# A change to a kernel

A Trainium2 kernel in raw Bass. Each change is traced through the code before it is run; then its result is given, and at the end why.

## The inputs

From the reference program:

~~~python
D_MODEL = 1024
BATCH = 1
SEQ = 256
DEPTH = 2
CHUNK = 64
MIX_WIDTH = D_MODEL
N_MIXERS = 4
GROUP_WIDTH = MIX_WIDTH // N_MIXERS
POOL_WINDOWS = (2, 4, 8, 16)
POOL_GROUP = GROUP_WIDTH // len(POOL_WINDOWS)
SGU_HEADS = 4
SGU_BLOCK = 128
SGU_HEAD_DIM = GROUP_WIDTH // SGU_HEADS
LRU_BLOCKS = 4
LRU_BLOCK_DIM = GROUP_WIDTH // LRU_BLOCKS
CONV_WIDTH = 4
LRU_C = 8.0
HGRN_HEADS = 4
HGRN_HEAD_DIM = GROUP_WIDTH // HGRN_HEADS
N_IN_SLICES = 9
IN_WIDTH = N_IN_SLICES * GROUP_WIDTH
D_FF = 7 * D_MODEL // 2
N_EXPERTS = 8
TOP_K = 2
N_DENSE = (DEPTH + 1) // 2
N_MOE = DEPTH // 2
EPS = 1e-6
MIN_FORGET = 1e-30
kernel_name = 'hybrid_stream_block'
~~~

The reference program's inputs, by name, type and shape:

~~~text
x: float32 [1, 256, 1024]
c: float32 [1, 1024]
w_mod: float32 [2, 1024, 6144]
b_mod: float32 [2, 6144]
norm_mix: float32 [2, 1024]
norm_ffn: float32 [2, 1024]
norm_final: float32 [1024]
w_in: float32 [2, 1024, 2304]
w_out: float32 [2, 1024, 1024]
pool_w: float32 [2, 4, 64, 64]
pool_scale: float32 [2, 256]
pool_out_norm: float32 [2, 256]
sgu_ws: float32 [2, 4, 128, 128]
sgu_b: float32 [2, 4, 128]
sgu_out_norm: float32 [2, 256]
conv_w: float32 [2, 4, 256]
conv_b: float32 [2, 256]
lru_wa: float32 [2, 4, 64, 64]
lru_ba: float32 [2, 256]
lru_wx: float32 [2, 4, 64, 64]
lru_bx: float32 [2, 256]
lru_lambda: float32 [2, 256]
lru_out_norm: float32 [2, 256]
hgrn_gamma: float32 [2, 256]
hgrn_out_norm: float32 [2, 256]
ffn_w1: float32 [1, 1024, 3584]
ffn_w3: float32 [1, 1024, 3584]
ffn_w2: float32 [1, 3584, 1024]
router_w: float32 [1, 1024, 8]
router_b: float32 [1, 8]
moe_w1: float32 [1, 8, 1024, 3584]
moe_w3: float32 [1, 8, 1024, 3584]
moe_w2: float32 [1, 8, 3584, 1024]
~~~

## The kernel

This version passes the check below. Parts that the changes do not touch are left out, as marked.

~~~python
from contextlib import ExitStack
import concourse.bass as bass
from concourse import mybir
P = 128
D = 1024
KB = D // P
T = 256
TT = T // P
DEPTH = 2
G = 256
CB = G // P
HD = 64
NH = G // HD
WINDOWS = (2, 4, 8, 16)
CONV = 4
LRU_C = 8.0
DFF = 7 * D // 2
W = 512
NJ = DFF // W
HB = W // P
NE = 8
SLOTS = P
EPS = 1e-6
MIN_FORGET = 1e-30
C = 16
NC = T // C
CT_ = P // C
RING = 6
EDGE = P + 16
LN_FLOOR = 2.0 ** -60
F32 = mybir.dt.float32
F32R = mybir.dt.float32r
I32 = mybir.dt.int32
ALU = mybir.AluOpType
ACT = mybir.ActivationFunctionType
X = mybir.AxisListType.X
ROWS = {}
_at = 0
for _name, _n in (("norm_mix", KB), ("norm_ffn", KB), ("pool_scale", CB), ("pool_out", CB), ("sgu_out", CB),
                  ("conv_w", CONV * CB), ("conv_b", CB), ("lru_ba", CB), ("lru_bx", CB), ("lambda", CB),
                  ("lru_out", CB), ("hgrn_out", CB), ("gamma", DEPTH * CB),
                  ("b_sh1", KB), ("b_sc1", KB), ("b_sh2", KB), ("b_sc2", KB)):
    ROWS[_name] = (_at, _n)
    _at += _n
NROWS = _at
COLS = {n: i * G for i, n in enumerate(("pa", "pu", "pv", "px", "pg", "dq", "dfz", "di", "dg"))}
GROUPS = ("dfz", "di", "dq", "px", "pg", "pv", "dg", "pu", "pa")
WIN_ORDER = (3, 2, 1, 4, 0)
MOD_PARTS = ("sh1", "sc1", "sh2", "sc2", "g1", "g2")
MOD_COL = {"sh1": 0, "sc1": 1, "g1": 2, "sh2": 3, "sc2": 4, "g2": 5}
FFN_ORDER = ([("w1", 0), ("w3", 0)]
             + [x for j in range(1, NJ) for x in (("w1", j), ("w3", j), ("w2", j - 1))] + [("w2", NJ - 1)])
NCH = len(FFN_ORDER)
GATHER = 4
UNITS = 2 * NCH
HIGHS = 3
assert UNITS % HIGHS == 0
QUARTERS = [u for j in range(NJ + 1) for u in
            ([(w, j, 2 * i + hb) for i in range(2) for w in ("w1", "w3") for hb in range(2)] if j < NJ else [])
            + ([("w2", j - 1, hb) for hb in range(HB)] if j else [])]
QUARTER = {u: m for m, u in enumerate(QUARTERS)}
PAIR = 2
assert PAIR * NCH % RING == 0 and NE % PAIR == 0
GROUPS_OF = [(0, 1), (2, 3), (4, 5), (6,)]
WIDE = 2 * W
def _ups(J):
    halves = range(2) if len(GROUPS_OF[J]) == 2 else range(1)
    return [(w, J, h) for w in ("w1", "w3") for h in halves]
MOE_ORDER = []
for _J in range(len(GROUPS_OF)):
    MOE_ORDER += _ups(_J)
    if _J:
# ... lines 73 to 78 stand in the diff
class Steps:
    def __init__(self, sem, names):
        self.sem, self.names = sem, names
        self.count = 0
        self.index = {n: i + 1 for i, n in enumerate(names)}
    def at(self, name, rep=0):
        return rep * len(self.names) + self.index[name]
    def said(self, name):
        assert self.names[self.count % len(self.names)] == name, (self.names[self.count % len(self.names)], name)
        self.count += 1
N_ROW_LOADS = 17
STORES = 3
FIRST_CONSTS = 10
DVE_K = 6
MIX_CONSTS = 22
N_CONSTS = 81
CHAIN = CB * (NC - 1)
STEPS = {
    "pre_v":
        ("params neg abs min gm gd0 gd1 gs gr p0 p1 c1 lb0 lb1 lbo lbn ls lk0 lk1").split(),
    "pre_a":
        ("c gexp lexp lln").split(),
    "pre_t":
        ("c rows").split(),
    "mod_v":
        ("c0k0 c0k1 c0k2 c0k3 c0k4 c0k5 c0k6 c0k7 c1k0 c1k1 c1k2 c1k3 c1k4 c1k5 c1k6 c1k7").split(),
    "first_v":
        ("c0k0 c0k1 c0k2 c0k3 c0k4 c0k5 c1k0 c1k1 c1k2 c1k3 c1k4 c1k5").split(),
    "mod_t":
        ("sum").split(),
    "mod_e":
        ("add fin").split(),
    "gate_t":
        ("sum").split(),
    "gate_v":
        ("g0 g1").split(),
    "norm_v":
        ("rc0 xn0 rc1 xn1 h2 h3 h6 h7").split(),
    "norm_a":
        ("sq0 rt0 sq1 rt1 h0 h1 h4 h5").split(),
    "norm_t":
        ("t0 t1 t2 t3").split(),
    "mix_v":
        ("wst f0 f1 k0 k1 fa fb kc lf b0 b1 bk kd v vx0 vx1 vx2 vx3 vx4 vx5 vx6 vx7 cv00 cv01 cv02 xc0 "
         "cv10 cv11 cv12 xc1 qt a2 m m0 ix bb hs0 hs1 yc_raw sf0 sf1 mu vc0 vc1 rvr vn0 vn1 yb_raw rec_d "
         "od yd0 yd1 rec_c yc0 yc1 rec_b yb0 yb1 rec_a ya0 ya1").split(),
    "mix_a":
        ("sig lna lnb lnk eb ea kh q kt xp gate_c gv0 gv1 r0 r1 i0 i1 a0 a1 th0 th1 sm gate_d sqc sv0 sv1 "
         "rv gu pa sqd rtd rtc pd sqb rtb ps0 ps1 sqa rta").split(),
    "mix_t":
        ("dfz ws di dq kt px u0 u1 u2 u3 u4 u5 u6 u7 pg pv wa wx sc0 dg pu pa sc1 o z ssd ssc aband ssb "
         "apool ssa wout0 wout1 wout2 wout3").split(),
    "tri_d":
        ("d").split(),
    "tri_e":
        ("e").split(),
    "tri_q":
        ("q").split(),
    "chain_v":
        ("s").split(),
    "res_v":
        ("r0 r1 r2 r3 r4 r5 r6 r7").split(),
    "ffn_v":
        ("a0 a1").split(),
    "ffn_a":
        ("s0 s1").split(),
    "part_a":
        ("h0 h1 a0 a1 a2 a3 a4 a5 a6").split(),
    "part_v":
        ("h0 h1 a0 a1 a2 a3 a4 a5 a6").split(),
    "ffn_h":
        ("q").split(),
    "ffn_l":
        ("q").split(),
    "ffn_u":
        ("q").split(),
    "route_v":
        ("lgt lg max0 eq0 cand0 first0 pick0 lg2 max1 eq1 cand1 first1 pick1 sel diff ch1 ch0 one w1 w2 sw1 sw2 wt ch2 "
         "most most_i idle").split(),
    "route_a":
# ... lines 159 to 196 left out
def hybrid_stream_block(nc, a, out):
    ctx = ExitStack()
    with ctx:
# ... lines 200 to 211 left out
        xn = sb("xn", [P, TT, D])
        y_t = xn[:, :, :].rearrange("p t (b c) -> p (t b) c", c=T)
# ... lines 214 to 217 left out
        ident, ones, head_ones, triu, lower, before, iota_f = (consts[:, i, :] for i in range(7))
# ... lines 219 to 278 left out
        bank = [ctx.enter_context(nc.psum_tensor(f"bank{i}", [P, W], F32)) for i in range(8)]
# ... lines 280 to 298 left out
        gate_t, gate_v = steps("gate_t"), steps("gate_v")
# ... lines 300 to 366 left out
        number = {key: n for n, (key, _, _) in enumerate(chunks)}
# ... lines 368 to 416 left out
        def _(eng):
            for n, (key, src, _) in enumerate(chunks):
# ... lines 419 to 467 left out
        def _(eng):
# ... lines 469 to 488 left out
            made(eng.affine_select(out=ident, in_=ident, compare_op=ALU.is_equal, fill=0.0, base=0,
# ... lines 490 to 526 left out
            for g, win in enumerate(WINDOWS):
# ... lines 528 to 531 left out
                for m, n in ((band_a[:, g, :], EDGE), (band_b[:, g, :], P)):
# ... lines 533 to 536 left out
                    made(eng.tensor_tensor(m[:, 0:P], m[:, 0:P], ident, ALU.subtract))
# ... lines 538 to 553 left out
        def _(eng):
            mm = nc.tensor.matmul
            def row_sum_columns(l, part):
# ... lines 557 to 565 left out
                for k in range(KB):
                    ins = mm(b[:, n * KB + k:n * KB + k + 1], mod_acc[:, n % 2, k * P:(k + 1) * P], ones[:, 0:1],
                             start=not more, stop=True, skip_group_check=more)
                mark(ins.then_inc(mod_t.sem, 1), mod_t, "sum")
            def first_columns(n, half):
                key = ("mod", 0, MOD_PARTS[n], half)
                arrived(eng, key)
                for k in range(DVE_K, KB):
                    for i in range(KB // 2):
                        c = n * KB + half * KB // 2 + i
                        mm(mod_bank(0, n)[:, c:c + 1], wide(key)[:, k, i * P:(i + 1) * P], c_act[:, k:k + 1],
                           start=half == 0 and k == DVE_K and i == 0, stop=False, skip_group_check=True)
            def row_sum_wide(l, which, b):
# ... lines 579 to 581 left out
                for half in range(2):
                    ins = mm(b[half][:, :], ones, mod_acc[:, n % 2, half * W:(half + 1) * W], start=True, stop=True)
                mark(ins.then_inc(gate_t.sem, 1), gate_t, "sum")
            def turn_xn(q):
                for tt in range(TT):
                    eng.wait_ge(norm_v.sem, norm_v.at(f"xn{tt}", q))
                    for b in range(4):
                        for i in range(2):
                            ins = nc.tensor.transpose(bank[4 + b][:, i * T + tt * P:i * T + (tt + 1) * P],
                                                      xn[:, tt, (2 * b + i) * P:(2 * b + i + 1) * P], ident)
# ... lines 592 to 596 left out
            def mixers(l):
                free = {"px": (mix_a, "sig"), "pg": (mix_v, "v"), "pv": (mix_a, "q"), "dg": (mix_a, "xp"),
                        "pu": (mix_a, "gate_c"), "pa": (mix_a, "gv1")}
                def project(name):
# ... lines 601 to 607 left out
                    for i in range(2):
                        for k in range(KB):
                            if name == "dfz" and i == 0 and k % 2 == 0:
                                h_made(2 * l, k)
                            if name in ("di", "pv", "pa"):
                                ins = mm(b[:, i * G:(i + 1) * G], h_t[:, k, i * P:(i + 1) * P], w[:, k, off:off + G],
                                         start=k == 0, stop=k == KB - 1)
                            else:
                                ins = mm(b[:, i * T:(i + 1) * T], w[:, k, off + i * P:off + (i + 1) * P], h_t[:, k, :],
                                         start=k == 0, stop=k == KB - 1)
                    mark(ins.then_inc(mix_t.sem, 1), mix_t, name)
                def channel_sum(b, src, name):
                    for i in range(CB):
                        ins = mm(b[:, 0:T], ones, src[:, i * T:(i + 1) * T], start=i == 0, stop=i == CB - 1)
# ... lines 622 to 624 left out
                for h in range(NH):
                    ins = nc.tensor.transpose(bank[3][:, h * P:(h + 1) * P], ws_t[:, h, :], ident)
# ... lines 627 to 630 left out
                for tt in range(TT):
                    for i in range(CB):
                        ins = nc.tensor.transpose(bank[4][:, tt * G + i * P:tt * G + (i + 1) * P],
                                                  tmp[:, 4, i * T + tt * P:i * T + (tt + 1) * P], ident)
# ... lines 635 to 637 left out
                for n, (i, tt, q) in enumerate((i, tt, q) for i in range(CB) for tt in range(TT) for q in range(2)):
# ... lines 639 to 641 left out
                    ins = mm(b[q * HD:(q + 1) * HD, :], tmp[:, 5, tt * G + h * HD:tt * G + (h + 1) * HD],
# ... lines 643 to 649 left out
                for k, name in ((1, "wa"), (2, "wx")):
                    for i in range(CB):
                        ins = mm(bank[3 + k][:, i * T:(i + 1) * T], blocks[:, k, i, :], tmp[:, 7, i * T:(i + 1) * T],
                                 start=True, stop=True)
                    mark(ins.then_inc(mix_t.sem, 1), mix_t, name)
                def scores(i):
                    for r in range(C):
                        eng.wait_ge(tri_q.sem, tri_q.at("q", (l * CB + i) * C + r))
                        for tt in range(TT):
                            c0 = (tt * CB + i) * 2 * C
                            ins = mm(bank[6][:, c0 + r:c0 + 2 * C:C],
# ... lines 661 to 671 left out
                for tt in range(TT):
                    eng.wait_ge(mix_v.sem, mix_v.at(f"sf{tt}", l))
                    for h in range(NH):
                        q, i = h % 2, h // 2
                        mm(bank[3][q * HD:(q + 1) * HD, i * T + tt * P:i * T + (tt + 1) * P],
# ... lines 677 to 679 left out
                for h in range(NH):
                    q, i = h % 2, h // 2
                    for c in range(1, NC):
                        ins = mm(bank[3][q * HD:(q + 1) * HD, i * T + c * C:i * T + (c + 1) * C],
# ... lines 684 to 690 left out
                for tt in range(TT):
                    for i in range(CB):
                        mm(bank[4][:, i * T + tt * P:i * T + (tt + 1) * P], row_sel[:, i, :], sgu_bias[:, :],
                           start=tt == 0 and i == 0, stop=False, skip_group_check=True)
                for tt in range(TT):
                    for h in range(NH):
                        q, i = h % 2, h // 2
                        ins = mm(bank[4][q * HD:(q + 1) * HD, i * T + tt * P:i * T + (tt + 1) * P],
# ... lines 699 to 707 left out
                mark(mm(bank[7][:, :], head_ones, tmp[:, 2, :], start=True, stop=True).then_inc(mix_t.sem, 1),
# ... lines 709 to 711 left out
                channel_sum(bank[5], tmp[:, 8, :], "ssc")
                eng.wait_ge(mix_a.sem, mix_a.at("pa", l))
                eng.wait_ge(mix_v.sem, mix_v.at("sf1", l))
                eng.wait_ge(s_const, N_CONSTS)
                for g in range(NH):
                    q, i = g % 2, g // 2
                    mm(bank[6][q * HD:(q + 1) * HD, i * T:i * T + EDGE], tmp[:, 11, g * HD:(g + 1) * HD],
                       band_a[:, g, :], start=i == 0, stop=False, skip_group_check=True)
                    ins = mm(bank[6][q * HD:(q + 1) * HD, i * T + P:(i + 1) * T],
                             tmp[:, 11, G + g * HD:G + (g + 1) * HD], band_b[:, g, :],
                             start=False, stop=True, skip_group_check=True)
                mark(ins.then_inc(mix_t.sem, 1), mix_t, "aband")
                eng.wait_ge(mix_a.sem, mix_a.at("sqb", l))
                eng.wait_ge(mix_a.sem, mix_a.at("rtd", l))
                channel_sum(bank[7], tmp[:, 4, :], "ssb")
                eng.wait_ge(mix_a.sem, mix_a.at("pd", l))
                eng.wait_ge(mix_v.sem, mix_v.at("yb_raw", l))
                for i in range(CB):
                    ins = mm(bank[4][:, i * T:(i + 1) * T], blocks[:, 0, i, :], tmp[:, 6, i * T:(i + 1) * T],
                             start=True, stop=True)
                mark(ins.then_inc(mix_t.sem, 1), mix_t, "apool")
                eng.wait_ge(mix_a.sem, mix_a.at("rtb", l))
                row_sum_wide(l, 0, (bank[6], bank[7]))
                eng.wait_ge(mix_a.sem, mix_a.at("sqa", l))
                eng.wait_ge(mix_a.sem, mix_a.at("rtc", l))
                channel_sum(bank[5], tmp[:, 1, :], "ssa")
                for half in range(2):
                    arrived(eng, ("wout", l, half))
                for name in ("gate_d", "gu", "pa"):
                    eng.wait_ge(mix_a.sem, mix_a.at(name, l))
                eng.wait_ge(mix_v.sem, mix_v.at("od", l))
                for n, (name, g) in enumerate((("yc1", 2), ("yd1", 3), ("yb1", 1), ("ya1", 0))):
                    eng.wait_ge(mix_v.sem, mix_v.at(name, l))
                    for tt in range(TT):
                        for half in range(2):
                            for i in range(2 * g, 2 * g + 2):
                                ins = mm(bank[2 * tt + half][:, :], y_t[:, i, tt * P:(tt + 1) * P],
                                         wide(("wout", l, half))[:, i, :], start=n == 0 and i == 2 * g,
                                         stop=n == 3 and i == 2 * g + 1)
                            if n == 3:
                                mark(ins.then_inc(mix_t.sem, 1), mix_t, f"wout{2 * tt + half}")
                if l:
                    eng.wait_ge(res_v.sem, res_v.at("r2", 2 * l))
                    row_sum_wide(l, 1, (bank[0], bank[1]))
            def ffn():
                for m, (kind, j, hb) in enumerate(QUARTERS):
                    if m == 4:
                        row_sum_wide(0, 1, (bank[6], bank[7]))
                    eng.wait_ge(ffn_l.sem, ffn_l.at("q", m))
                    w_h, w_l = quarter_high(m), quarter(ring_low, QUARTERS[m])
                    if kind != "w2":
                        i = hb // 2
                        b = bank[i] if kind == "w1" else bank[2 + i]
                        if hb % 2 == 0 and j:
                            if kind == "w1":
                                eng.wait_ge(ffn_a.sem, ffn_a.at(f"s{i}", j - 1))
                            else:
                                eng.wait_ge(ffn_v.sem, ffn_v.at(f"a{i}", j - 1))
                        if kind == "w1" and hb == 0 and 3 <= j < 7:
                            eng.wait_ge(mod_e.sem, mod_e.at("fin", 4 + j - 3))
                        for k in range(KB):
                            if m == 0 and k % 4 == 0:
                                eng.wait_ge(part_v.sem, part_v.at(f"h{k // 4}"))
                            o = b[:, hb % 2 * T:(hb % 2 + 1) * T]
                            mm(o, w_h[:, k, :], h_high[:, k, :], start=k == 0, stop=False)
                            mm(o, w_l[:, k, :], h_high[:, k, :], start=False, stop=False)
                            ins = mm(o, w_h[:, k, :], h_low[:, k, :], start=False, stop=k == KB - 1)
                    else:
                        if hb == 0:
                            if j == 0:
                                eng.wait_ge(gate_v.sem, gate_v.at("g1", 1))
                            if 1 <= j < 5:
                                row_sum_columns(1, MOD_PARTS[j - 1])
                            eng.wait_ge(part_v.sem, part_v.at(f"a{j}"))
                        high = gated_high(j)[:, hb // 2, hb % 2 * T:(hb % 2 + 1) * T]
                        low_ = tmp_r[:, 2 + 2 * (j % 2) + hb // 2, hb % 2 * T:(hb % 2 + 1) * T]
                        for tt in range(TT):
                            for half in range(2):
                                o, c, t = bank[4 + 2 * tt + half][:, :], slice(half * W, (half + 1) * W), slice(tt * P, (tt + 1) * P)
                                mm(o, high[:, t], w_h[:, 0, c], start=j == 0 and hb == 0, stop=False)
# ... lines 792 to 797 stand in the diff
                    if k % 2 == 0:
                        h_made(3, k)
                    ins = mm(bank[2][0:NE, 0:T], router[:, k, :], h_t[:, k, :], start=k == 0, stop=k == KB - 1)
                mark(ins.then_inc(route_t.sem, 1), route_t, "rows")
                eng.wait_ge(route_v.sem, route_v.at("lgt", 0))
                for tt in range(TT):
# ... lines 804 to 809 stand in the diff
                ins = mm(bank[2][:, 64 + NE:64 + 2 * NE], before, route[:, 8, 1, :], start=False, stop=True)
                mark(ins.then_inc(route_t.sem, 1), route_t, "pos")
# ... lines 812 to 817 stand in the diff
                    for tt in range(TT):
                        ins = mm(b[:, k * P:(k + 1) * P], xn[:, tt, (first + k) * P:(first + k + 1) * P],
                                 dispatch[:, u, tt, :], start=tt == 0, stop=tt == TT - 1)
                mark(ins.then_inc(gather_t.sem, 1), gather_t, name)
            def experts(q):
                eng.wait_ge(disp_v.sem, disp_v.at("d1", q * NE))
                gather(bank[4], 0, 0, "g0")
                gather(bank[5], 0, 4, "g1")
                if q:
                    eng.wait_ge(slot_a.sem, slot_a.at("spread"))
                if q == 0:
                    for g in range(NE // PAIR):
                        for u in range(PAIR):
                            one_expert(q, g, u)
                else:
                    with eng.Fori(0, NE // PAIR) as g:
                        for u in range(PAIR):
                            one_expert(q, g, u)
                combine(combined(q, expert(q, 0, NE)))
            def one_expert(q, g, u):
                r = expert(q, g, u)
                old = combined(q, r)
                def three(out_, x_h, x_l, w_h, w_l, first, last):
                    mm(out_, x_h, w_h, start=first, stop=False)
                    mm(out_, x_h, w_l, start=False, stop=False)
                    return mm(out_, x_l, w_h, start=False, stop=last)
                def up(J, name, first):
                    n_j = len(GROUPS_OF[J])
                    cols = n_j * W
                    per = KB // 2 // n_j
                    for half in range(n_j):
                        if J == 0 and name == "w1":
                            eng.wait_ge(fill_v.sem, fill_v.at("lb" if half else "la", r))
                        i = MOE_ORDER.index((name, J, half))
                        w_l = moe_low(u, i).rearrange("p (k n) -> p k n", n=cols)
                        for part in range(2):
                            m = 2 * i + part
                            w_h = w_high[:, m % HIGHS, :].rearrange("p (k n) -> p k n", n=cols)
                            eng.wait_ge(low_made, unit_at(r, m))
                            for kk in range(per):
                                k = (2 * half + part) * per + kk
                                for jj in range(n_j):
                                    c = slice(jj * W, (jj + 1) * W)
                                    ins = three(bank[first + jj][:, :], x_high[:, u % 2, k, :], x_low[:, u % 2, k, :],
                                                w_h[:, kk, c], w_l[:, part * per + kk, c], k == 0, k == KB - 1)
                            ins.then_inc(unit_used, 1)
                def turn(j):
                    eng.wait_ge(moe_v.sem, moe_v.at(f"m{j}", r))
                    for hb in range(W // P):
                        ins = nc.tensor.transpose(bank[6 + j % 2][:, hb * P:(hb + 1) * P],
                                                  act_m[:, j % 2, hb * P:(hb + 1) * P], ident)
                    mark(ins.then_inc(moe_t.sem, 1), moe_t, f"t{j}")
                def down(j):
                    i = MOE_ORDER.index(("w2", j, 0))
                    eng.wait_ge(moe_v.sem, moe_v.at(f"al{j}", r))
                    w_l = moe_low(u, i).rearrange("p (b n) -> p b n", n=D)
                    for part in range(2):
                        m = 2 * i + part
                        w_h = w_high[:, m % HIGHS, :].rearrange("p (b n) -> p b n", n=D)
                        eng.wait_ge(low_made, unit_at(r, m))
                        for half in range(2):
                            c = slice(half * W, (half + 1) * W)
                            for bb in range(HB // 2):
                                hb = part * HB // 2 + bb
                                h = slice(hb * P, (hb + 1) * P)
                                ins = three(bank[4 + half][:, :], act_high[:, j % 2, h], act_low[:, j % 2, h],
                                            w_h[:, bb, c], w_l[:, hb, c], j == 0 and hb == 0,
                                            j == NJ - 1 and hb == HB - 1)
                        ins.then_inc(unit_used, 1)
                def last_down(j):
                    i = MOE_ORDER.index(("w2", j, 0))
                    eng.wait_ge(moe_v.sem, moe_v.at(f"al{j}", r))
                    w_l = moe_low(u, i).rearrange("p (b n) -> p b n", n=D)
                    for half in range(2):
                        c = slice(half * W, (half + 1) * W)
                        for part in range(2):
                            m = 2 * i + part
                            w_h = w_high[:, m % HIGHS, :].rearrange("p (b n) -> p b n", n=D)
                            eng.wait_ge(low_made, unit_at(r, m))
                            for bb in range(HB // 2):
# ... lines 898 to 913 left out
                for tt in range(TT):
                    ins = nc.tensor.transpose(bank[7][:, tt * P:(tt + 1) * P], dispatch[:, u, tt, :], ident)
# ... lines 916 to 957 left out
            def combine(rep):
                for tt, half, b in COMBINE:
                    if tt == 0:
                        eng.wait_ge(comb_a.sem, comb_a.at(f"yh{half}", rep))
                    mm(bank[b][:, :], spread[:, tt * P:(tt + 1) * P], y_high[:, half * W:(half + 1) * W],
# ... lines 963 to 965 left out
                    mark(mm(bank[b][:, :], spread[:, tt * P:(tt + 1) * P], y_low[:, half * W:(half + 1) * W],
# ... lines 967 to 969 left out
            mark(nc.tensor.transpose(bank[2][:, 0:KB], c_row[:, :], ident[0:KB, 0:KB]).then_inc(pre_t.sem, 1),
# ... lines 971 to 976 left out
            for l in range(DEPTH):
                turn_xn(2 * l)
                if l == 0:
                    eng.wait_ge(s_rows, 16 * N_ROW_LOADS)
                    for ll in range(DEPTH):
                        ins = nc.tensor.transpose(bank[3][:, ll * P:ll * P + NROWS], prow[:, ll, :], ident[0:NROWS, 0:NROWS])
# ... lines 983 to 998 left out
        def _(eng):
# ... lines 1000 to 1035 left out
                    done(eng, tt_(mod_tmp[:, :], b, bias, ALU.add).then_inc(mod_e.sem, 1), mod_e, "add", rep)
# ... lines 1037 to 1050 left out
            def norm_x(q):
                for tt in range(TT):
# ... lines 1053 to 1055 left out
                    done(eng, ts_(xn[:, tt, :], x[:, tt, :], norm_s[:, 2, tt:tt + 1], None, ALU.mult).then_inc(norm_v.sem, 1),
                         norm_v, f"xn{tt}", q)
# ... lines 1058 to 1254 left out
            def ffn():
# ... lines 1256 to 1260 left out
                for m, (kind, j, hb) in enumerate(QUARTERS):
                    if m >= HIGHS:
                        quarter_rest(m)
                    if m >= 2 and QUARTERS[m - 2][0] == "w3" and QUARTERS[m - 2][2] % 2 == 1:
                        _, jj, hh = QUARTERS[m - 2]
# ... lines 1266 to 1526 left out
        def _(eng):
# ... lines 1528 to 1654 left out
            def ffn():
# ... lines 1656 to 1660 left out
                for m, (kind, j, hb) in enumerate(QUARTERS):
# ... lines 1662 to 1664 left out
                    if m >= HIGHS and QUARTERS[m - HIGHS][0] == "w1" and QUARTERS[m - HIGHS][2] % 2 == 1:
                        _, jj, hh = QUARTERS[m - HIGHS]
# ... lines 1667 to 1873 left out
~~~

## The check

Each version is built for the chip and then run in the instruction-level simulator with its race detector on. The run must end, and the outputs must be finite and agree with the reference within bounds. A version can fail by a data race, a semaphore race, a deadlock, NaN or inf, wrong values, a read of memory that it has not written, or a refusal by the build. The simulator fills memory that was never written with NaN and refuses most reads of bytes that still belong to an earlier tile. The race detector takes semaphore waits and drains, with what follows from them, as order. Queue order serves between TensorE's matmuls and transposes, except in the row-tile case below; on another engine it does not order a compute instruction's write after an earlier compute instruction's read, whatever the distance. It also counts as data races, when nothing orders them, two engines on one PSUM bank and 32-partition quadrant, reads included; two matmuls from different row tiles of one tiling mode into one bank and quadrant; and two Pool instructions in which different Q7 cores both read or both write the same 16 partitions, the cores being counted from each operand's start partition. A wait on an engine's compute instruction covers its earlier compute instructions. Most reads of SBUF or PSUM bytes last written under another tensor's name are refused, padding included.

## Change 1, to the kernel above

~~~diff
--- before.py
+++ after.py
@@ -73,6 +73,7 @@
         MOE_ORDER += [("w2", j, 0) for j in GROUPS_OF[_J - 1]]
 MOE_ORDER += [("w2", j, 0) for j in GROUPS_OF[-1]]
 assert len(MOE_ORDER) == NCH
+IDLE_BANK = 6
 COMBINE = ((0, 0, 6), (1, 0, 4), (0, 1, 7), (1, 1, 5))
 def last_unit(kind, J):
     return max(2 * i + 1 for i, c in enumerate(MOE_ORDER) if c[:2] == (kind, J))
@@ -792,6 +793,9 @@
                                 mm(o, high[:, t], w_l[:, 0, c], start=False, stop=False)
                                 ins = mm(o, low_[:, t], w_h[:, 0, c], start=False, stop=j == NJ - 1 and hb == HB - 1)
                     mark(ins.then_inc(ffn_u.sem, 1), ffn_u, "q")
+            def keep_busy(b, count):
+                for _ in range(count):
+                    mm(b[:, 0:W], ident, xn[:, 0, 0:W], start=True, stop=True)
             def routing():
                 eng.wait_ge(s_router, 32)
                 for k in range(KB):
@@ -804,6 +808,7 @@
                     ins = nc.tensor.transpose(bank[3][:, tt * NE:(tt + 1) * NE], logits_t[:, tt * P:(tt + 1) * P],
                                               ident[0:NE, 0:NE])
                 mark(ins.then_inc(route_t.sem, 1), route_t, "logits")
+                keep_busy(bank[2], 3)
                 eng.wait_ge(route_v.sem, route_v.at("sel", 0))
                 mm(bank[2][:, 64:64 + NE], before, route[:, 8, 0, :], start=True, stop=True)
                 mm(bank[2][:, 64 + NE:64 + 2 * NE], ones, route[:, 8, 0, :], start=True, stop=False)
@@ -812,6 +817,7 @@
                 mm(bank[3][:, 64:64 + NE], ones, route[:, 8, 0, :], start=True, stop=False)
                 ins = mm(bank[3][:, 64:64 + NE], ones, route[:, 8, 1, :], start=False, stop=True)
                 mark(ins.then_inc(route_t.sem, 1), route_t, "most")
+                keep_busy(bank[IDLE_BANK], 3)
                 eng.wait_ge(gate_v.sem, gate_v.at("g1", 2 * DEPTH - 1))
             def gather(b, u, first, name):
                 for k in range(4):
~~~

### Trace

1. The hunks in order.
 - Hunk 1 adds the module constant `IDLE_BANK = 6`.
 - Hunk 2 defines `keep_busy(b, count)`: TensorE matmuls writing `b[:, 0:W]` (128 partitions, 512 fp32 columns) from `ident` and `xn[:, 0, 0:W]`, with no increment.
 - Hunk 3 calls it on `bank[2]`, three times, after the "logits" mark and before the wait for `sel`.
 - Hunk 4 calls it on `bank[IDLE_BANK]`, i.e. `bank[6]`, three times, after the "most" mark and before the wait on `gate_v`.

2. Are the new operands legal? `ident` is a [128,128] slice of `consts` and `xn` is `sb("xn", [P, TT, D])`, so K=128, M=128, N=512. The output is 512×4 = 2048 bytes, one whole bank, which the Trainium skill gives as the limit for a matmul. The kernel already has the same shape in `mm(b[half][:, :], ones, mod_acc[...W], start=True, stop=True)`, and `xn` is already a matmul operand beside fp32 data in `gather`. `W` is the module constant 512, and the function is defined before `routing` calls it.

3. Is `xn` written before the read? `norm_x(3)` writes `xn[:, tt, :]` for tt 0 and 1 and marks `xn0`, `xn1`. TensorE runs `turn_xn(2 * l)`, and the pass with q=3 must wait `norm_v.at("xn0", 3)` before its transposes, whose results `routing` uses through `h_made(3, k)`. Columns 0..511 of tt 0 lie inside what `xn0` covers. The name is right too: `y_t` is a view of the same tensor. The values are finite normalised rows.

4. Can a later writer of `xn` overtake the new reads? `gather` reads all of `xn` on the same queue after `routing`, so the data must survive until then, and anyone who waits for those gathers also covers the earlier matmuls. Writers in the left-out lines are not visible; nothing printed writes `xn` between the two.

5. `bank[2]`, first call. The router matmuls write `bank[2][0:NE, 0:T]` for k=0..7 and mark "rows". Would the fill destroy the logits before they are copied? TensorE then executes `eng.wait_ge(route_v.sem, route_v.at("lgt", 0))`, the step that follows "rows" and yields `logits_t`. The transposes read `logits_t` from SBUF and write `bank[3]`. So the bank 2 copy is complete before the first fill.

6. The fill touches quadrants 1 to 3 as well, which the router's 8 output rows never did. Who last read those? `mixers(1)` put `wout2` in `bank[2][:, :]` (tt=1, half=0), consumed by the residual steps `res_v`. Those residuals feed `x`, then `norm_x(3)`, whose `xn0`/`xn1` marks were waited on in `turn_xn(3)`. Given that a wait covers the vector engine's earlier instructions, these reads are ordered.

7. While the three fills run, the vector engine works on `lg` from `bank[3]`, a different bank. The Trainium skill places a collision in the same bank and quadrant, so banks 2 and 3 do not meet. When `sel` arrives, `mm(bank[2][:, 64:64 + NE], before, ..., start=True, stop=True)` follows on TensorE. The skill says matmuls complete in program order, and `start=True` clears the bank's bits and overwrites.
 - Columns 72..79: first `ones` with `start=True, stop=False`, then `before` with `start=False`. The stale identity product is overwritten, not added to.
 - The reader waits "pos", marked after these, so it follows the fills.

8. Row tiles: the fills use K=128, as do the router and `before` matmuls in bank 2. The K=8 transposes are in bank 3. No pair from different row tiles shares the bank.

9. `bank[6]`, second call. Is it idle? `turn_xn(3)` wrote banks 4..7; b=2 puts blocks 4 and 5 in bank 6, read into `h_t` by steps `h4`, `h5` of `norm_a`. The router loop calls `h_made(3, 4)` and then multiplies `h_t[:, 4]` and `h_t[:, 5]`. The body of `h_made` is left out, but since no wait stands at odd k, it must cover both blocks for that operand to be ready. Both reads are therefore done long before "most".

10. Others on bank 6: the second gate sums for layer 1 use `(bank[0], bank[1])`, so the pending `g1` reader touches those. After `routing`, the first two `gather` calls use banks 4 and 5. The next use of bank 6 is `turn(j)` with j=0, and `COMBINE` comes later, TensorE writes in queue order; their readers wait on marks issued later.

11. Semaphores: no increment was added, and the "logits", "pos" and "most" marks sit on the same instructions as before. No wait count moves and no cycle arises.

12. Forecast: a pass. The riskiest access is the full-height fill of `bank[2]`, closed by the wait for `lgt` and, for the upper quadrants, by the `xn` waits after the residual. The remaining doubt is an unseen reader of bank 6 or writer of `xn`.

Verdict before the run: it passes the check (chance of passing: 89 in 100).

### Result

The version passed the check. It also gave the right result on a Trainium2 chip.

## Why change 1 passed

A near version failed with a data race:

~~~text
PsumBankConflict: PSUM bank conflict (core 0): DVE READ(bank0) and the earlier PE WRITE(bank0) both use PSUM bank 0, partitions 0-31, and nothing orders them: the earlier instruction is PE instruction #2586 and engine DVE is only synchronized with PE instructions through #2583.
Prior Instruction I-4007 :  PE Matmult out=[dt.float32@bank0_set:[[512, 128], [1, 512]]] in=[dt.float32@xn_set:[[2048, 128], [1, 512]], dt.float32@consts_set:[[896, 128], [1, 128]]] start_tensor_calc=True stop_tensor_calc=True tile_size=(128, 128) tile_position=(0, 0) 
[cut]
~~~

From that version to this one:

~~~diff
--- before.py
+++ after.py
@@ -74,5 +74,5 @@
 MOE_ORDER += [("w2", j, 0) for j in GROUPS_OF[-1]]
 assert len(MOE_ORDER) == NCH
-IDLE_BANK = 0
+IDLE_BANK = 6
 COMBINE = ((0, 0, 6), (1, 0, 4), (0, 1, 7), (1, 1, 5))
 def last_unit(kind, J):
~~~

The change is most easily broken by the bank chosen for `keep_busy(bank[IDLE_BANK], 3)`. That call stands before `eng.wait_ge(gate_v.sem, gate_v.at("g1", 2 * DEPTH - 1))`, and each fill is a `start=True, stop=True` matmul over all 512 columns and 128 partitions. The layer 1 gate sums, made by `row_sum_wide(l, 1, (bank[0], bank[1]))`, may still await their VectorE reader at that point.

`IDLE_BANK = 6` keeps the fills off banks 0 and 1. Bank 6 was last filled by `turn_xn` with blocks 4 and 5. The router matmuls take those blocks from `h_t` before "most".

The near version differs only in `IDLE_BANK = 0`. Its message names a PE write to bank 0 reading `xn_set` and `consts_set`, instruction #2586, and a DVE read of bank 0 synchronized only through #2583. That gap of three fits the three fills after "most". The reader is likely the gate step that `g1` completes; the message does not name its line. The deciding rule is in the message: two engines on one bank and quadrant with nothing ordering them. The Trainium skill's PSUM page says such accesses raise an error, and a `start=True` fill could also overwrite sums not yet read.

The trace in hindsight. The forecast was right. Steps 9 and 10 decided it: step 9 shows bank 6 drained into `h_t` before "most", and step 10 places the pending gate sums in `(bank[0], bank[1])`.

Step 3 rests on the left-out call of `turn_xn` with q=3, step 6 on the left-out residual body, and step 9 infers the left-out body of `h_made`. Step 12 ranked another access as riskiest; the near run points to the choice of idle bank.

The pass settles, for the simulator, both doubts left in step 12: an unseen reader of bank 6 and an unseen writer of `xn`. The right result on the chip agrees.

To carry over. When filler matmuls are put in front of a wait, list the PSUM banks whose readers that wait stands for, and check that the fill's bank is none of them and that its own last reader is already ordered before the fill.
